# A change to a kernel

A Trainium2 kernel in Tile. Each change is traced through the code before it is run; then its result is given, and at the end why.

## The inputs

From the reference program:

~~~python
D_MODEL = 1024
BATCH = 1
SEQ = 1024
DEPTH = 1
EPS = 1e-6
SC_WIDTH = 1024
SC_CONV_WIDTH = 3
SSM_D_INNER = 1024
SSM_HEADDIM = 64
SSM_HEADS = SSM_D_INNER // SSM_HEADDIM
SSM_GROUPS = 4
SSM_HPG = SSM_HEADS // SSM_GROUPS
SSM_STATE = 128
SSM_CONV_WIDTH = 4
SSM_CHUNK = 128
SSM_CONV_DIM = SSM_D_INNER + 2 * SSM_GROUPS * SSM_STATE
GLA_HEADS = 4
GLA_KEY_DIM = D_MODEL // 2
GLA_VAL_DIM = D_MODEL
GLA_HEAD_K = GLA_KEY_DIM // GLA_HEADS
GLA_HEAD_V = GLA_VAL_DIM // GLA_HEADS
GLA_GATE_RANK = 16
GLA_GATE_NORMALIZER = 16.0
GLA_CHUNK = 64
N_BRANCHES = 3
D_FF = 4 * D_MODEL
SPLIT_SIZES = (
    SC_WIDTH, SC_WIDTH, SC_WIDTH,
    SSM_D_INNER, SSM_CONV_DIM, SSM_HEADS,
    GLA_KEY_DIM, GLA_KEY_DIM, GLA_VAL_DIM, GLA_VAL_DIM, GLA_GATE_RANK,
    N_BRANCHES * D_MODEL,
)
IN_WIDTH = 12320
kernel_name = "hybrid_conv_ssd_gla_block"
_drawn_inputs = setup_inputs
def setup_inputs(seed: int = 0) -> dict:
    key = jax.random.key(seed)
    ks = jax.random.split(key, 24)
    f32 = jnp.float32
    def nrm(k, shape, scale):
        return jax.random.normal(k, shape, f32) * scale
    dt0 = jnp.exp(jax.random.uniform(ks[7], (DEPTH, SSM_HEADS), f32, math.log(1e-3), math.log(1e-1)))
    return {
        "x": nrm(ks[0], (BATCH, SEQ, D_MODEL), 1.0),
        "norm_mix_w": 1.0 + nrm(ks[1], (DEPTH, D_MODEL), 0.02),
        "w_in": nrm(ks[2], (DEPTH, D_MODEL, IN_WIDTH), D_MODEL ** -0.5),
        "conv_a_w": nrm(ks[3], (DEPTH, SC_CONV_WIDTH, SC_WIDTH), SC_CONV_WIDTH ** -0.5),
        "w_out_a": nrm(ks[4], (DEPTH, SC_WIDTH, D_MODEL), SC_WIDTH ** -0.5),
        "ssm_conv_w": nrm(ks[5], (DEPTH, SSM_CONV_WIDTH, SSM_CONV_DIM), SSM_CONV_WIDTH ** -0.5),
        "ssm_conv_b": nrm(ks[6], (DEPTH, SSM_CONV_DIM), 0.02),
        "ssm_dt_bias": dt0 + jnp.log(-jnp.expm1(-dt0)),
        "ssm_a_log": jnp.log(jax.random.uniform(ks[8], (DEPTH, SSM_HEADS), f32, 1.0, 16.0)),
        "ssm_d": 1.0 + nrm(ks[9], (DEPTH, SSM_HEADS), 0.1),
        "ssm_norm_w": 1.0 + nrm(ks[10], (DEPTH, SSM_D_INNER), 0.02),
        "w_out_ssm": nrm(ks[11], (DEPTH, SSM_D_INNER, D_MODEL), SSM_D_INNER ** -0.5),
        "gla_w_gk2": nrm(ks[12], (DEPTH, GLA_GATE_RANK, GLA_KEY_DIM), GLA_GATE_RANK ** -0.5),
        "gla_b_gk": nrm(ks[13], (DEPTH, GLA_KEY_DIM), 0.1),
        "gla_norm_w": 1.0 + nrm(ks[14], (DEPTH, GLA_HEAD_V), 0.02),
        "w_out_gla": nrm(ks[15], (DEPTH, GLA_VAL_DIM, D_MODEL), GLA_VAL_DIM ** -0.5),
        "w_o": nrm(ks[16], (DEPTH, D_MODEL, D_MODEL), D_MODEL ** -0.5),
        "norm_mlp_w": 1.0 + nrm(ks[17], (DEPTH, D_MODEL), 0.02),
        "w_mlp_up": nrm(ks[18], (DEPTH, D_MODEL, D_FF), D_MODEL ** -0.5),
        "w_mlp_down": nrm(ks[19], (DEPTH, D_FF, D_MODEL), D_FF ** -0.5),
        "norm_f_w": 1.0 + nrm(ks[20], (D_MODEL,), 0.02),
    }
def setup_inputs(seed=0):
    import zlib
    import numpy as np
    out = dict(_drawn_inputs(seed))
    spreads = {}
    factors = {'ssm_conv_b': 4.13,
     'ssm_norm_w': 6.615,
     'gla_b_gk': 4.717,
     'gla_norm_w': 8.0,
     'norm_mlp_w': 3.618,
     'norm_f_w': 2.96}
    for name, (base, spread) in spreads.items():
        noise = np.random.default_rng([zlib.crc32(name.encode()), seed]).standard_normal(out[name].shape)
        drawn = base * np.exp(spread * noise) if base else spread * noise
        out[name] = __import__('jax').numpy.asarray(drawn.astype(out[name].dtype))
    for name, factor in factors.items():
        out[name] = (out[name] * factor).astype(out[name].dtype)
    return out
~~~

## The kernel

This version passes the check below. Parts that the changes do not touch are left out, as marked.

~~~python
from contextlib import ExitStack
import numpy as np
import concourse.bass as bass
import concourse.tile as tile
from concourse import mybir
from concourse._compat import with_exitstack
F32 = mybir.dt.float32
F32R = mybir.dt.float32r
U32 = mybir.dt.uint32
AF = mybir.ActivationFunctionType
ALU = mybir.AluOpType
PSUM = bass.MemoryType.PSUM
DRAM = bass.MemoryType.DRAM
P = 128
D = 1024
T = 1024
KT = D // P
H = 512
EPS = 1e-6
N_FF = 32
XS, BM, CM, QQ, KK, GATE0 = 0, 8, 12, 16, 20, 24
N_PLAIN = 6
PAIR_A, PAIR_AB, PAIR_GATE, PAIR_Z, PAIR_G = 0, 8, 12, 21, 25
C_NMIX, C_CA, C_CS, C_CB, C_D, C_SN, C_GB, C_GN, C_NM, C_NF, C_DTB, C_ALOG = (
    0, 8, 32, 96, 112, 120, 128, 132, 134, 142, 150, 151)
N_COLS = 152
@with_exitstack
def hybrid_block_kernel(ctx: ExitStack, tc: tile.TileContext, xT, w_in, w_v, w_pair, w_gk2, w_small, w_out, w_o,
                        w_up, w_dn, cols, ident, causal, place, outT):
    nc = tc.nc
    V, S, G, PE = nc.vector, nc.scalar, nc.gpsimd, nc.tensor
    const = ctx.enter_context(tc.tile_pool(name="const", bufs=1))
    dram = ctx.enter_context(tc.tile_pool(name="dram", bufs=1, space=DRAM))
    wp = ctx.enter_context(tc.tile_pool(name="wp", bufs=1))
    psums = ExitStack()
    psg = psums.enter_context(tc.tile_pool(name="psg", bufs=4, space=PSUM))
    pss = psums.enter_context(tc.tile_pool(name="pss", bufs=4, space=PSUM))
    uid = [0]
    def nm(s):
        uid[0] += 1
        return f"{s}_{uid[0]}"
    def small_psum():
        return pss.tile([P, H], F32, tag="s", name=nm("ps"))
    col = const.tile([P, N_COLS], F32, name="col")
    nc.sync.dma_start(col, cols)
    def c1(i):
        return col[:, i : i + 1]
    def load_w(src):
        raw = wp.tile([P, H], F32, tag="wf", name=nm("wf"), bufs=7)
        nc.sync.dma_start(raw, src)
        return raw
    def new_w():
        return wp.tile([P, H], F32, tag="wf", name=nm("wt"), bufs=7)
    def split_w(raw, pool=None):
        hi = wp.tile([P, H], F32R, tag="wh", name=nm("wh"), bufs=4)
        S.copy(hi, raw)
        lo = (pool or wp).tile([P, H], F32R, tag="wl", name=nm("wl"), bufs=1 if pool else 3)
        V.tensor_sub(lo, raw, hi.bitcast(F32))
        return hi, lo
    banks = [psg]
    def bank():
        return banks[0].tile([P, H], F32, tag="g", name=nm("pg"))
    def hs(h):
        return slice(h * H, (h + 1) * H)
    def kc(t, k):
        return t[:, k * P : (k + 1) * P]
    def gemm(src, a_hi, a_lo, order=range(KT), halves=None, new=None):
        w = halves or [split_w(load_w(src[i])) for i in range(2)]
        ps = [(new or bank)() for _ in range(2)]
        for n, k in enumerate(order):
            hi, lo = (kc(t, k % 4) for t in w[k // 4])
            for x, a, first, last in ((hi, a_hi, True, False), (hi, a_lo, False, False), (lo, a_hi, False, True)):
                for h in range(2):
                    PE.matmul(ps[h], lhsT=x, rhs=a[k][:, hs(h)], start=(n == 0 and first),
                              stop=(n == len(order) - 1 and last))
        return ps
    def strassen(src, ops, cc):
        def product(ps, w, op, start):
            hi, lo = split_w(w)
            for k in range(4):
                a_hi, a_lo = op[k]
                for n, (x, a) in enumerate(((hi, a_hi), (hi, a_lo), (lo, a_hi))):
                    PE.matmul(ps, lhsT=kc(x, k), rhs=a, start=(start and k == 0 and n == 0), stop=(k == 3 and n == 2),
                              skip_group_check=True)
        a11, a12, s4, a22, s1, n2, s3 = ops
        b11, b12, b21, b22 = (load_w(src[i]) for i in range(4))
        t1, t2 = new_w(), new_w()
        p1, p3 = bank(), bank()
        m1, w7, u4 = (cc.tile([P, H], F32, tag=n, name=nm(n), bufs=2) for n in ("m1", "w7", "u4"))
        product(p1, b11, a11, True)
        V.tensor_sub(t1, b12, b11)
        S.copy(m1, p1)
        V.tensor_sub(b12, b22, b12)
        product(p3, b12, s3, True)
        yield
        V.tensor_sub(t2, t1, b22)
        p2, p4 = bank(), bank()
        product(p2, t2, n2, True)
        V.tensor_tensor(m1, p2, m1, ALU.add)
        V.tensor_tensor(w7, p3, m1, ALU.add)
        product(p4, t1, s1, True)
        product(p1, b21, a12, False)
        V.tensor_add(b21, b21, t2)
        V.tensor_tensor(u4, p4, w7, ALU.add)
        yield
        product(p3, b21, a22, True)
        product(p4, b22, s4, False)
        V.tensor_tensor(w7, p3, w7, ALU.add)
        V.tensor_tensor(m1, p4, m1, ALU.add)
        yield p1, m1, w7, u4
    def split(src, hi, lo, scale=None):
        if scale is None:
            S.copy(hi, src)
            V.tensor_sub(lo, src, hi.bitcast(F32))
        else:
            S.activation(hi, src, AF.Copy, scale=scale)
            V.scalar_tensor_tensor(lo, src, scale, hi.bitcast(F32), ALU.mult, ALU.subtract)
    def a_sums(fa, fb, s1, n2, s3, s4, new, sa=None, sb=None):
        t = new()
        V.tensor_sub(t, fa[:, hs(0)], fa[:, hs(1)])
# ... lines 121 to 137 left out
    rbc = const.tile([P, T], F32, name="rbc")
    onesd = const.tile([P, P], F32, name="onesd")
    G.memset(onesd, 1.0 / D)
    ones256 = const.tile([P, P], F32, name="ones256")
    G.memset(ones256, 1.0 / 256.0)
    epsc = const.tile([P, 1], F32, name="epsc")
    G.memset(epsc, EPS)
    ms_d = dram.tile([4, T], F32, name="ms_d")
    rs_d = dram.tile([4, T], F32, name="rs_d")
    yr_d = {b: dram.tile([KT, P, T], F32, name=f"yr_d{b}") for b in (0, 2)}
    y_d = [dram.tile([KT, P, T], F32, name=f"y_d{b}") for b in range(3)]
    g_d = dram.tile([3 * KT, 2, P, H], F32, name="g_d")
    acum_d = dram.tile([16, T], F32, name="acum_d")
    ea_d = dram.tile([16, T], F32, name="ea_d")
    ap = ctx.enter_context(tc.tile_pool(name="ap", bufs=1))
    def parts(pool, tag):
        return ([pool.tile([P, T], F32R, tag=f"{tag}h{k}", name=nm(f"{tag}h")) for k in range(KT)],
                [pool.tile([P, T], F32R, tag=f"{tag}l{k}", name=nm(f"{tag}l")) for k in range(KT)])
    xh, xl = parts(ap, "a")
    def mean_rows(ps, ones, t):
        for h in range(2):
            PE.matmul(ps[32 * h : 32 * h + 32], lhsT=ones[:, 0:32], rhs=t[:, hs(h)], start=True, stop=True)
    stage = ExitStack()
    pp = stage.enter_context(tc.tile_pool(name="pp", bufs=1, side="right"))
    def wide(name):
        return pp.tile([P, T], F32, tag="w", name=nm(name), bufs=2)
    mw = ExitStack()
    mc = mw.enter_context(tc.tile_pool(name="mc", bufs=1))
    sp = mw.enter_context(tc.tile_pool(name="sp", bufs=1))
    p0s = ExitStack()
    p0 = p0s.enter_context(tc.tile_pool(name="p0", bufs=1, side="right"))
    x0 = [p0.tile([P, T], F32, name=f"x0_{k}") for k in range(KT)]
    wsm = sp.tile([P, KT, 32], F32, tag="st", name="wsm", bufs=2)
    ps = small_psum()
    ready = const.tile([P, 1], F32, name="ready")
    S.activation(ready, epsc, AF.Exp)
    for _ in range(8):
# ... lines 175 to 183 left out
    for k in range(KT):
        sq = sp.tile([P, T], F32, tag="ce" if k % 4 else "mt", name=nm("sq"), bufs=3)
# ... lines 186 to 193 left out
    for h, ps in enumerate((ps, small_psum())):
        for n, sq in enumerate(sums):
            PE.matmul(ps, lhsT=onesd, rhs=sq[:, hs(h)], start=(n == 0), stop=(n == 1))
        S.activation(rbc[:, hs(h)], ps, AF.Sqrt, bias=epsc)
        V.reciprocal(rbc[:, hs(h)], rbc[:, hs(h)])
    def plain_proj(src, out, new=None, **kw):
        ps = gemm(src, xh, xl, new=new, **kw)
        for h in range(2):
            V.tensor_tensor(out[:, hs(h)], ps[h], rbc[:, hs(h)], ALU.mult)
    def in_proj(j, out, func=AF.Copy, scale=1.0):
        ps = gemm(w_in[j], xh, xl)
        for h in range(2):
            S.activation(out[:, hs(h)], ps[h], func, scale=scale)
        return ps
    idn = mc.tile([P, P], F32, name="idn")
    nc.sync.dma_start(idn, ident)
    cmask = mc.tile([P, P], U32, name="cmask")
    nc.sync.dma_start(cmask, causal.bitcast(U32))
    wgk = mc.tile([P, H], F32R, name="wgk")
# ... lines 213 to 215 left out
    gkx = mc.tile([P, T], F32R, name="gkx")
    G.memset(gkx.bitcast(F32), 0.0)
    gmask = mc.tile([P, H], F32, name="gmask")
    G.memset(gmask, 1.0)
    G.memset(gmask.rearrange("p (n l) -> p n l", l=P)[:, :, 0:1], 0.0)
    def sums(out, src):
        for h in range(2):
            V.tensor_tensor_scan(out[:, hs(h)], gmask, src[:, hs(h)], 0.0, ALU.mult, ALU.add)
    dtT = mc.tile([P, KT, 16], F32, name="dtT")
    weT = mc.tile([P, KT, 16], F32, name="weT")
    acT = mc.tile([P, KT, 16], F32, name="acT")
    decs = mc.tile([P, KT, 16], F32, name="decs")
    def late(tag, n=T):
        return lp.tile([P, n], F32, tag=tag, name=nm(tag))
    def ch(t, c):
        return t[:, c * P : (c + 1) * P]
    def dt_part(raw):
        for r in (32, 64, 96):
            S.copy(gkx[r : r + 16], raw[r : r + 16])
        gkl = sp.tile([P, T], F32R, tag="ce", name="gkl", bufs=3)
        V.tensor_sub(gkl[64:80], raw[64:80], gkx[64:80].bitcast(F32))
        S.copy(gkx[64:80], gkl[64:80].bitcast(F32))
        raw = raw[0:16]
        V.tensor_scalar(raw, raw, col[0:16, C_DTB : C_DTB + 1], None, ALU.add)
        al = col[0:16, C_ALOG : C_ALOG + 1].broadcast_to([16, P])
        ps = small_psum()
# ... lines 242 to 244 left out
        tmp = sp.tile([P, KT, KT, 16], F32, tag="mt", name="dt_tmp", bufs=3)
# ... lines 246 to 251 left out
        S.activation(e, e, AF.Exp, scale=-1.0)
        V.tensor_scalar(u, e, 1.0, None, ALU.add)
        S.activation(lu, u, AF.Ln)
        S.activation(iu, lu, AF.Exp, scale=-1.0)
# ... lines 256 to 262 left out
    def dt_sums(ad):
        ps = small_psum()
# ... lines 265 to 268 left out
        S.activation(decs, tot, AF.Exp, scale=256.0)
# ... lines 270 to 272 left out
        rows = [sp.tile([P, T], F32, tag="mt", name=nm("rows"), bufs=3)[0:16] for _ in range(2)]
# ... lines 274 to 282 left out
    def conv_rest(j, pre, out):
        cw = C_CS + 4 * j
        for i in range(1, 4):
            V.scalar_tensor_tensor(out[:, i:T], pre[:, 0 : T - i], c1(cw + 3 - i), out[:, i:T], ALU.mult, ALU.add)
        S.activation(pre, out, AF.Tanh)
        V.scalar_tensor_tensor(out, pre, 1.0, out, ALU.add, ALU.mult)
    def conv4(j, out):
        pre = wide("pre")
        src = in_proj(j, pre)
        cw = C_CS + 4 * j
        for h in range(2):
            S.activation(out[:, hs(h)], src[h], AF.Identity, scale=c1(cw + 3), bias=c1(C_CB + j))
        conv_rest(j, pre, out)
    def conv4_plain(j, pre, out):
        cw = C_CS + 4 * j
        S.activation(out, pre, AF.Identity, scale=c1(cw + 3), bias=c1(C_CB + j))
        conv_rest(j, pre, out)
    def bc_tiles():
        return [sp.tile([P, T], F32, tag=f"a{2 + i}", name=nm("bT")) for i in range(2)]
    def ssd_group(g, bT, cT, xs):
        cb = sp.tile([P, KT, P], F32, tag="b0", name=nm("cb"))
        btok = sp.tile([P, KT, P], F32, tag="b1", name=nm("btok"))
        xdt = lp.tile([P, KT, 256], F32, tag="c0", name=nm("xdt"))
        xwe = lp.tile([P, KT, 256], F32, tag="c1", name=nm("xwe"))
# ... lines 307 to 330 left out
        for q in range(4):
# ... lines 332 to 338 left out
            for i in range(2):
# ... lines 340 to 345 left out
                else:
                    tmp = sp.tile([P, 256], F32, tag="tmp", name=nm("tmp"), bufs=2)
# ... lines 348 to 350 left out
        for t in range(2):
            mts = []
            eb = sp.tile([P, T], F32, tag="ce", name=nm("eb"), bufs=3)
            for r in range(2):
                hd = 4 * g + 2 * t + r
                nc.sync.dma_start(eb[64 * r : 64 * r + 64], ea_d[hd : hd + 1, :].broadcast_to([64, T]))
                bc = sp.tile([P, T], F32, tag="bc", name=nm("bc"), bufs=2)
                nc.sync.dma_start(bc, acum_d[hd : hd + 1, :].broadcast_to([P, T]))
                mt = sp.tile([P, KT, P], F32, tag="mt", name=nm("mt"), bufs=3)
# ... lines 360 to 382 left out
    def gla_head(hd):
        def t4r(tag, bufs, name):
            return (lp if tag in "qk" else sp).tile([P, T], F32R, tag=tag, name=nm(name), bufs=bufs)
# ... lines 386 to 389 left out
        e, m, gc = (sp.tile([P, T], F32, tag="mt", name=nm(n), bufs=3) for n in ("e", "m", "gc"))
# ... lines 391 to 395 left out
        S.activation(e, e, AF.Exp, scale=-1.0)
        S.activation(e, e, AF.Ln, bias=1.0)
        V.tensor_sub(m, m, e)
        sums(gc, m)
        def blk(t):
            return t.rearrange("p (b l) -> p b l", l=P)
        g3 = blk(gc)
        dec = sp.tile([P, KT], F32, tag="dec", name=nm("dec"))
        S.activation(dec, g3[:, :, P - 1], AF.Exp, scale=1.0 / 16.0)
        V.tensor_tensor(blk(m), g3, g3[:, :, 63:64].broadcast_to([P, KT, P]), ALU.subtract)
        S.activation(e, m, AF.Exp, scale=1.0 / 16.0)
        S.activation(m, m, AF.Exp, scale=-1.0 / 16.0)
        qi, ke = (sp.tile([P, T], F32, tag="ce", name=nm(n), bufs=3) for n in ("qi", "ke"))
        S.activation(qi, gc, AF.Exp, scale=1.0 / 16.0)
        V.tensor_tensor(blk(ke), g3[:, :, P - 1 : P].broadcast_to([P, KT, P]), g3, ALU.subtract)
        S.activation(ke, ke, AF.Exp, scale=1.0 / 16.0)
# ... lines 412 to 415 left out
        vh = lp.tile([P, KT, 256], F32R, tag="c0", name=nm("vh"))
        vl = lp.tile([P, KT, 256], F32R, tag="c1", name=nm("vl"))
# ... lines 418 to 430 left out
        sb = sp.tile([P, KT, P], F32, tag="b0", name=nm("sb"))
# ... lines 432 to 438 left out
        sh, sl = t4r("mt", 3, "sh"), t4r("mt", 3, "sl")
# ... lines 440 to 448 left out
        def prod3(out, a, b, start, stop):
            for n, (x, y) in enumerate(((a[0], b[0]), (a[0], b[1]), (a[1], b[0]))):
                PE.matmul(out, lhsT=x, rhs=y, start=(start and n == 0), stop=(stop and n == 2))
        o = [sp.tile([P, 4, 256], F32, tag="bc", name=nm("o"), bufs=2) for _ in range(2)]
        ss = sp.tile([P, KT], F32, tag="ss", name=nm("ss"))
        prev = ph = None
        for b2 in range(4):
            po = small_psum()
            pk = small_psum()
            for b in (2 * b2, 2 * b2 + 1):
# ... lines 459 to 465 left out
                if b < KT - 1:
                    st = sp.tile([P, 256], F32, tag="st", name=nm("st"), bufs=2)
# ... lines 468 to 472 left out
                    ph = [sp.tile([P, 256], F32R, tag="st" + t, name=nm("st" + t), bufs=2) for t in "hl"]
# ... lines 474 to 476 left out
            for b in (2 * b2, 2 * b2 + 1):
                junk = sp.tile([P, 256], F32, tag="tmp", name=nm("junk"), bufs=2)
                S.activation(junk, o[b // 4][:, b % 4, :], AF.Square, accum_out=ss[:, b : b + 1])
        S.activation(ss, ss, AF.Sqrt, bias=epsc, scale=1.0 / 256.0)
# ... lines 481 to 483 left out
        for t in range(2):
            ot = sp.tile([P, T], F32, tag="ce", name=nm("ot"), bufs=3)
# ... lines 486 to 491 left out
    def gate_plain(j):
        gt = wide("gt")
        in_proj(GATE0 + j, gt, AF.Tanh, scale=0.5)
        for h in range(2):
            nc.gpsimd.dma_start(g_d[j][h], gt[:, hs(h)])
    dt_raw = sp.tile([P, T], F32, tag="b0", name="dt_raw")
    pres = [wide("pre0"), wide("pre1")] + [sp.tile([P, T], F32, tag="bc", name=nm("pre"), bufs=2) for _ in range(2)]
# ... lines 499 to 509 left out
    placed = sp.tile([P, P], F32, tag="tmp", name="placed", bufs=2)
    nc.sync.dma_start(placed, place)
    strips = sp.tile([P, T], F32, tag="b1", name="strips")
    for h in range(2):
        ps = small_psum()
# ... lines 515 to 520 left out
        ps = small_psum()
        PE.matmul(ps, lhsT=placed, rhs=strips[:, hs(h)], start=True, stop=True)
# ... lines 523 to 532 left out
        split(x0[k], xh[k], xl[k], scale=c1(C_NMIX + k))
    p0s.close()
    lp = mw.enter_context(tc.tile_pool(name="lp", bufs=1, side="right", reuse_waits="tile"))
# ... lines 536 to 550 left out
    for j in range(N0, N_PLAIN):
        gate_plain(j)
    mw.close()
    psums.close()
    psb = ctx.enter_context(tc.tile_pool(name="psb", bufs=8, space=PSUM, reuse_waits="tile"))
    banks[0] = psb
    bp = ctx.enter_context(tc.tile_pool(name="bp", bufs=1, reuse_waits="tile"))
    def s_ops(pool, tag):
        ops = []
        for i in range(3):
            t = [[pool.tile([P, T], F32R, tag=f"{tag}{c}{3 * n + i}", name=nm("so")) for n in range(2)] for c in "hl"]
            ops.append([tuple(t[c][k // 2][:, hs(k % 2)] for c in range(2)) for k in range(4)])
        return ops
    order = (6, 7, 0, 1, 2, 3, 4, 5)
    with tc.tile_pool(name="xb", bufs=1, reuse_waits="tile") as xb:
# ... lines 566 to 570 left out
        ops = (a11, a12, s4, a22, s1, n2, s3)
        def row(name):
            return xb.tile([P, T], F32, tag="r", name=nm(name), bufs=6)
        def piece():
            return xb.tile([P, H], F32, tag="w7", name=nm("st"), bufs=2)
# ... lines 576 to 582 left out
        def gate_done(i, c):
            first = wide("g0")[:, hs(0)]
            for (h, n), src in zip(((1, 1), (0, 1), (1, 0), (0, 0)), (c[3], c[1], c[2], c[0])):
                dst = first if (h, n) == (0, 0) else src
                S.activation(dst, src, AF.Tanh, scale=0.5)
                nc.gpsimd.dma_start(g_d[N_PLAIN + 2 * i + n][h], dst)
        us = {}
        def a_done(j, c):
            c00, c01, c10, c11 = c
            p, u = row("p"), row("u")
            V.tensor_tensor(p[:, hs(0)], c00, c01, ALU.mult)
            V.tensor_tensor(p[:, hs(1)], c10, c11, ALU.mult)
            cw = C_CA + 3 * j
            S.activation(u, p, AF.Copy, scale=c1(cw + 2))
            for t in range(1, 3):
                V.scalar_tensor_tensor(u[:, t:T], p[:, 0 : T - t], c1(cw + 2 - t), u[:, t:T], ALU.mult, ALU.add)
            us[j] = u
        def ab_done(i, c):
            for h in range(2):
                for n in range(2):
                    u = us[2 * i + n]
                    V.tensor_tensor(u[:, hs(h)], c[2 * h + n], u[:, hs(h)], ALU.mult)
            for n in range(2):
                nc.gpsimd.dma_start(y_d[1][2 * i + n], us.pop(2 * i + n))
        def silu_times(b, i, c):
            rows = [row("yr") for _ in range(2)]
            for n in range(2):
                nc.sync.dma_start(rows[n], yr_d[b][2 * i + n])
            first = wide("z0")[:, hs(0)]
            for (h, n), src in zip(((1, 1), (0, 1), (1, 0), (0, 0)), (c[3], c[1], c[2], c[0])):
                dst = first if (h, n) == (0, 0) else src
                y = rows[n][:, hs(h)]
                V.scalar_tensor_tensor(y, src, 0.5, y, ALU.mult, ALU.mult)
                S.activation(dst, src, AF.Tanh, scale=0.5)
                V.scalar_tensor_tensor(y, dst, 1.0, y, ALU.add, ALU.mult)
            return rows
        def z_done(g, c):
# ... lines 620 to 624 left out
            def norm():
# ... lines 626 to 630 left out
                ms = xb.tile([P, KT], F32, tag="ms", name=nm("ms"), bufs=2)
# ... lines 632 to 640 left out
            later.append(norm)
        def g_done(hd, c):
            y = silu_times(2, hd, c)
            for n in range(2):
                nc.gpsimd.dma_start(y_d[2][2 * hd + n], y[n])
# ... lines 646 to 653 left out
        steps = [strassen(w_pair[at + i], ops, xb) for at, _, i in todo]
        next(steps[0])
        for n, (_, done, i) in enumerate(todo):
# ... lines 657 to 663 left out
        early = [row("ye") for _ in range(6)]
        for k, t in zip(order, early):
            nc.sync.dma_start(t, y_d[0][k])
        first_y = parts(bp, "b")
        for k, t in zip(order, early):
            split(t, first_y[0][k], first_y[1][k])
    mp = ctx.enter_context(tc.tile_pool(name="mp", bufs=1, reuse_waits="tile"))
    merged = [mp.tile([P, T], F32, tag=f"m{j}", name=nm("mg")) for j in range(KT)]
    with tc.tile_pool(name="yb", bufs=1, reuse_waits="tile") as yb:
        def piece():
            return yb.tile([P, H], F32, tag="gt", name=nm("gt"), bufs=3)
        for n, (b, pool, tag) in enumerate(((0, bp, "b"), (2, ap, "a"), (1, bp, "b"))):
            hi, lo = first_y if n == 0 else parts(pool, tag)
            for k in order[6:] if n == 0 else order:
                raw = wide("yr")
                nc.sync.dma_start(raw, y_d[b][k])
# ... lines 680 to 693 left out
        x2 = [mp.tile([P, T], F32, tag=f"m{j}", name=nm("x2")) for j in range(KT)]
# ... lines 695 to 700 left out
        ops = (a11, a12, s4, a22, s1, n2, s3)
        def residual(j, ps):
            xt = wide("xt")
            nc.sync.dma_start(xt, xT[j])
            for h in range(2):
                V.scalar_tensor_tensor(x2[j][:, hs(h)], ps[h], 0.5, xt[:, hs(h)], ALU.mult, ALU.add)
        def operands(j):
            split(x2[j], h2[j], l2[j], scale=c1(C_NM + j))
        def square(j, first):
            if first:
                S.activation(rbc, x2[j], AF.Square)
            else:
                sq = wide("sq")
                S.activation(sq, x2[j], AF.Square)
                G.tensor_tensor(rbc, rbc, sq, ALU.add)
# ... lines 716 to 719 left out
        last = (3, 7)
        ps = {j: [bank() for _ in range(2)] for j in last}
# ... lines 722 to 730 left out
        def x2_sums(k, s1_too, new):
            a_sums(x2[k], x2[k + 4], s1[k] if s1_too else None, n2[k], s3[k], s4[k], new, c1(C_NM + k), c1(C_NM + k + 4))
        for k in range(3):
            x2_sums(k, False, piece)
        for j in last:
            residual(j, ps[j])
        for j in last:
            operands(j)
        for j in last:
            square(j, False)
    stage.close()
    with tc.tile_pool(name="fb", bufs=1, reuse_waits="tile") as fb:
        n_pairs = N_FF // 2
        def fpiece(tag, n=H):
            return fb.tile([P, H], F32, tag=tag, name=nm(tag), bufs=1 if tag == "g0" else 2)[:, 0:n]
        def up_plain(i):
            c = [gemm(None, h2, l2, (0, 4, 1, 5, 2, 6, 3, 7), [split_w(load_w(w_up[i][n + m])) for m in (0, 2)])
                 for n in range(2)]
            return c[0][0], c[1][0], c[0][1], c[1][1]
        def up_done(c, last=False):
            pool, tag = (bp, "b") if last else (ap, "a")
            g_hi, g_lo = ([pool.tile([P, T], F32R, tag=f"{tag}{t}{6 + n}", name=nm("g" + t)) for n in range(2)]
                          for t in "hl")
            for (h, n), src in zip(((1, 1), (0, 1), (1, 0), (0, 0)), (c[3], c[1], c[2], c[0])):
                dst = src if src.tensor.name.startswith(("m1", "w7", "u4")) else fpiece("g0")
                S.activation(dst, src, AF.Relu)
                S.activation(dst, dst, AF.Square)
                split(dst, g_hi[n][:, hs(h)], g_lo[n][:, hs(h)])
            return g_hi, g_lo
        def down(i, g_hi, g_lo, pieces):
            for jj in range(4):
                hi, lo = split_w(load_w(w_dn[i][jj]))
                for c2 in range(2):
                    j = 2 * jj + c2
                    ps = [bank() for _ in pieces]
                    for k in range(2):
                        cs = slice(k * 256 + c2 * P, k * 256 + c2 * P + P)
                        for m, (w, g) in enumerate(((hi, g_hi), (hi, g_lo), (lo, g_hi))):
                            for p, t in zip(ps, pieces):
                                PE.matmul(p[:, 0 : t.stop - t.start], lhsT=w[:, cs], rhs=g[k][:, t],
                                          start=(k == 0 and m == 0), stop=(k == 1 and m == 2))
                    for p, t in zip(ps, pieces):
                        V.tensor_tensor(x2[j][:, t], p[:, 0 : t.stop - t.start], x2[j][:, t], ALU.add)
        def last_norm(t, tail):
            n = t.stop - t.start
            ssum = fpiece("u4", n)
            sqs = []
            for j in range(KT):
                sq = fpiece("m1", n) if j else ssum
                S.activation(sq, x2[j][:, t], AF.Square)
                sqs.append(sq)
                if 0 < j < KT - 2:
                    G.tensor_tensor(ssum, ssum, sq, ALU.add)
                yield
            ps = bank()[:, 0:n]
            for m, sq in enumerate((ssum, *sqs[-2:])):
                PE.matmul(ps, lhsT=onesd, rhs=sq, start=(m == 0), stop=(m == 2))
            sd = fpiece("w7", n)
            V.tensor_tensor(sd, ps, rbc[:, t], ALU.add)
            S.activation(sd, sd, AF.Sqrt)
            V.reciprocal(sd, sd)
            yield
            for j in range(KT):
                if j % 2 == 0:
                    res = bp.tile([P, 2, H], F32, tag=f"bh{j // 2}", name=nm("res"))[:, :, 0:n]
                if tail:
                    S.activation(x2[j][:, t], x2[j][:, t], AF.Copy, scale=c1(C_NF + j))
                    (G if j % 3 == 1 else V).tensor_tensor(res[:, j % 2], x2[j][:, t], sd, ALU.mult)
                else:
                    V.scalar_tensor_tensor(res[:, j % 2], x2[j][:, t], c1(C_NF + j), sd, ALU.mult, ALU.mult)
                if j % 2:
                    nc.sync.dma_start(outT[j - 1 : j + 1, :, t].rearrange("j p t -> p j t"), res)
                yield
        steps = {i: strassen(w_up[i], ops, fb) for i in range(1, n_pairs)}
        plain = up_plain(0)
        for k in range(4):
            if k == 3:
                news = ["m1", "w7", "u4"]
                x2_sums(k, True, lambda: fpiece(news.pop(0)))
            else:
                t, t1 = fpiece("m1"), fpiece("w7")
                S.activation(t, x2[k + 4][:, hs(1)], AF.Copy, scale=c1(C_NM + k + 4))
                V.scalar_tensor_tensor(t1, x2[k][:, hs(1)], c1(C_NM + k), t, ALU.mult, ALU.add)
                split(t1, *s1[k])
        g = up_done(plain)
        for h in range(2):
            ps = bank()
            PE.matmul(ps, lhsT=onesd, rhs=rbc[:, hs(h)], start=True, stop=True)
            V.tensor_scalar(rbc[:, hs(h)], ps, EPS, None, ALU.add)
        for j in range(KT):
            (G if j % 2 else V).tensor_tensor(x2[j], x2[j], rbc, ALU.mult)
        for i in range(1, n_pairs - 1):
            for _ in range(3):
                c = next(steps[i])
            down(i - 1, *g, (slice(0, H), slice(H, T)))
            if i == 1:
                V.scalar_tensor_tensor(rbc, rbc, EPS, rbc, ALU.mult, ALU.mult)
            g = up_done(c)
        i = n_pairs - 1
        for _ in range(3):
            c = next(steps[i])
        gs = (g, up_done(c, last=True))
        wt = [[ap.tile([P, T], F32R, tag=f"a{t}{q}", name=nm("wd")) for q in range(4)] for t in "hl"]
        for n in range(8):
            split(load_w(w_dn[i - 1 + n // 4][n % 4]), *(wt[m][n // 2][:, hs(n % 2)] for m in range(2)))
        pieces = (slice(0, H), slice(H, H + 256), slice(H + 256, T))
        before = iter(())
        for n, t in enumerate(pieces):
            norm = last_norm(t, n == len(pieces) - 1)
            for j in range(KT):
                ps = bank()[:, 0 : t.stop - t.start]
                for part, (g_hi, g_lo) in enumerate(gs):
                    w = 4 * part + j // 2
                    hi, lo = (wt[m][w // 2] for m in range(2))
                    for k in range(2):
                        at = (w % 2) * H + k * 256 + (j % 2) * P
                        for m, (x, a) in enumerate(((hi, g_hi), (hi, g_lo), (lo, g_hi))):
                            PE.matmul(ps, lhsT=x[:, at : at + P], rhs=a[k][:, t], start=(part == 0 and k == 0 and m == 0),
                                      stop=(part == 1 and k == 1 and m == 2))
                V.tensor_tensor(x2[j][:, t], ps, x2[j][:, t], ALU.add)
                next(norm)
                if j:
                    next(before, None)
                    if j > 3:
                        next(before, None)
            before = norm
        for _ in before:
            pass
def _tiles(w):
    n = w.shape[1] // P
    return np.ascontiguousarray(w.reshape(2, 4, P, n, P).transpose(3, 0, 2, 1, 4)).reshape(n, 2, P, H)
def _pairs(w):
    n = w.shape[1] // (2 * P)
    return np.ascontiguousarray(w.reshape(2, 4, P, n, 2, P).transpose(3, 0, 4, 2, 1, 5)).reshape(n, 4, P, H)
def _columns(v):
    return v.reshape(-1, P).T
# ... lines 867 to 913 left out
def kernel(**inputs):
    import concourse.bacc as bacc
    from concourse.bass_utils import run_bass_kernel_spmd
    arrays = _layout({n: np.asarray(a) for n, a in inputs.items()})
    nc = bacc.Bacc("TRN2", target_bir_lowering=False, num_devices=1)
    aps = [nc.dram_tensor(f"in_{n}_dram", a.shape, F32, kind="ExternalInput").ap() for n, a in arrays.items()]
    out = nc.dram_tensor("out_dram", (KT, P, T), F32, kind="ExternalOutput").ap()
    with tile.TileContext(nc) as tc:
        hybrid_block_kernel(tc, *aps, out)
    r = run_bass_kernel_spmd(nc, [{f"in_{n}_dram": a for n, a in arrays.items()}], core_ids=[0])
    return np.ascontiguousarray(np.asarray(r.results[0]["out_dram"]).reshape(D, T).T).reshape(1, T, D)
~~~

## The check

Each version is built for the chip and then run in the instruction-level simulator with its race detector on. The run must end, and the outputs must be finite and agree with the reference within bounds. A version can fail by a data race, a semaphore race, a deadlock, NaN or inf, wrong values, a read of memory that it has not written, or a refusal by the build. The simulator fills memory that was never written with NaN and refuses most reads of bytes that still belong to an earlier tile. Tile gives a tile its slot at its first write; tiles of one tag take their slots in the order in which the code first writes them, while other ready work may be reordered; a deadlock over slots is found when the kernel is built.

## Change 1, to the kernel above

~~~diff
--- before.py
+++ after.py
@@ -149,7 +149,10 @@
     g_d = dram.tile([3 * KT, 2, P, H], F32, name="g_d")
     acum_d = dram.tile([16, T], F32, name="acum_d")
     ea_d = dram.tile([16, T], F32, name="ea_d")
-    ap = ctx.enter_context(tc.tile_pool(name="ap", bufs=1))
+    hd = [dram.tile([7, P, 4 * H], F32, name=f"hd{g}") for g in range(4)]
+    x2_d = dram.tile([KT, P, T], F32, name="x2_d")
+    early_pools = ExitStack()
+    ap = early_pools.enter_context(tc.tile_pool(name="ap", bufs=1))
     def parts(pool, tag):
         return ([pool.tile([P, T], F32R, tag=f"{tag}h{k}", name=nm(f"{tag}h")) for k in range(KT)],
                 [pool.tile([P, T], F32R, tag=f"{tag}l{k}", name=nm(f"{tag}l")) for k in range(KT)])
@@ -554,7 +557,7 @@
     psums.close()
     psb = ctx.enter_context(tc.tile_pool(name="psb", bufs=8, space=PSUM, reuse_waits="tile"))
     banks[0] = psb
-    bp = ctx.enter_context(tc.tile_pool(name="bp", bufs=1, reuse_waits="tile"))
+    bp = early_pools.enter_context(tc.tile_pool(name="bp", bufs=1, reuse_waits="tile"))
     def s_ops(pool, tag):
         ops = []
         for i in range(3):
@@ -667,7 +670,7 @@
         first_y = parts(bp, "b")
         for k, t in zip(order, early):
             split(t, first_y[0][k], first_y[1][k])
-    mp = ctx.enter_context(tc.tile_pool(name="mp", bufs=1, reuse_waits="tile"))
+    mp = early_pools.enter_context(tc.tile_pool(name="mp", bufs=1, reuse_waits="tile"))
     merged = [mp.tile([P, T], F32, tag=f"m{j}", name=nm("mg")) for j in range(KT)]
     with tc.tile_pool(name="yb", bufs=1, reuse_waits="tile") as yb:
         def piece():
@@ -739,69 +742,33 @@
         for j in last:
             square(j, False)
     stage.close()
+    n_pairs = N_FF // 2
+    A11, A12, A22, S3, S1, N2, S4 = range(7)
     with tc.tile_pool(name="fb", bufs=1, reuse_waits="tile") as fb:
-        n_pairs = N_FF // 2
-        def fpiece(tag, n=H):
-            return fb.tile([P, H], F32, tag=tag, name=nm(tag), bufs=1 if tag == "g0" else 2)[:, 0:n]
+        def fpiece(tag):
+            return fb.tile([P, H], F32, tag=tag, name=nm(tag), bufs=1 if tag == "g0" else 2)
         def up_plain(i):
             c = [gemm(None, h2, l2, (0, 4, 1, 5, 2, 6, 3, 7), [split_w(load_w(w_up[i][n + m])) for m in (0, 2)])
                  for n in range(2)]
             return c[0][0], c[1][0], c[0][1], c[1][1]
-        def up_done(c, last=False):
-            pool, tag = (bp, "b") if last else (ap, "a")
-            g_hi, g_lo = ([pool.tile([P, T], F32R, tag=f"{tag}{t}{6 + n}", name=nm("g" + t)) for n in range(2)]
-                          for t in "hl")
-            for (h, n), src in zip(((1, 1), (0, 1), (1, 0), (0, 0)), (c[3], c[1], c[2], c[0])):
-                dst = src if src.tensor.name.startswith(("m1", "w7", "u4")) else fpiece("g0")
-                S.activation(dst, src, AF.Relu)
-                S.activation(dst, dst, AF.Square)
-                split(dst, g_hi[n][:, hs(h)], g_lo[n][:, hs(h)])
-            return g_hi, g_lo
-        def down(i, g_hi, g_lo, pieces):
-            for jj in range(4):
-                hi, lo = split_w(load_w(w_dn[i][jj]))
-                for c2 in range(2):
-                    j = 2 * jj + c2
-                    ps = [bank() for _ in pieces]
-                    for k in range(2):
-                        cs = slice(k * 256 + c2 * P, k * 256 + c2 * P + P)
-                        for m, (w, g) in enumerate(((hi, g_hi), (hi, g_lo), (lo, g_hi))):
-                            for p, t in zip(ps, pieces):
-                                PE.matmul(p[:, 0 : t.stop - t.start], lhsT=w[:, cs], rhs=g[k][:, t],
-                                          start=(k == 0 and m == 0), stop=(k == 1 and m == 2))
-                    for p, t in zip(ps, pieces):
-                        V.tensor_tensor(x2[j][:, t], p[:, 0 : t.stop - t.start], x2[j][:, t], ALU.add)
-        def last_norm(t, tail):
-            n = t.stop - t.start
-            ssum = fpiece("u4", n)
-            sqs = []
-            for j in range(KT):
-                sq = fpiece("m1", n) if j else ssum
-                S.activation(sq, x2[j][:, t], AF.Square)
-                sqs.append(sq)
-                if 0 < j < KT - 2:
-                    G.tensor_tensor(ssum, ssum, sq, ALU.add)
-                yield
-            ps = bank()[:, 0:n]
-            for m, sq in enumerate((ssum, *sqs[-2:])):
-                PE.matmul(ps, lhsT=onesd, rhs=sq, start=(m == 0), stop=(m == 2))
-            sd = fpiece("w7", n)
-            V.tensor_tensor(sd, ps, rbc[:, t], ALU.add)
-            S.activation(sd, sd, AF.Sqrt)
-            V.reciprocal(sd, sd)
-            yield
-            for j in range(KT):
-                if j % 2 == 0:
-                    res = bp.tile([P, 2, H], F32, tag=f"bh{j // 2}", name=nm("res"))[:, :, 0:n]
-                if tail:
-                    S.activation(x2[j][:, t], x2[j][:, t], AF.Copy, scale=c1(C_NF + j))
-                    (G if j % 3 == 1 else V).tensor_tensor(res[:, j % 2], x2[j][:, t], sd, ALU.mult)
-                else:
-                    V.scalar_tensor_tensor(res[:, j % 2], x2[j][:, t], c1(C_NF + j), sd, ALU.mult, ALU.mult)
-                if j % 2:
-                    nc.sync.dma_start(outT[j - 1 : j + 1, :, t].rearrange("j p t -> p j t"), res)
-                yield
-        steps = {i: strassen(w_up[i], ops, fb) for i in range(1, n_pairs)}
+        def up_done(i, c):
+            blk = [None] * 4
+            for n in (3, 1, 2, 0):
+                blk[n] = c[n] if c[n].tensor.name.startswith(("m1", "w7", "u4")) else fpiece("g0")
+                S.activation(blk[n], c[n], AF.Relu)
+                S.activation(blk[n], blk[n], AF.Square)
+            b11, b12, b21, b22 = blk
+            sa, sb = (ap.tile([P, T], F32, tag=f"a{t}{6 + i % 2}", name=nm("sh")) for t in "hl")
+            at = slice((i % 4) * H, (i % 4 + 1) * H)
+            V.tensor_sub(sa[:, hs(0)], b11, b21)
+            V.tensor_add(sa[:, hs(1)], b21, b22)
+            V.tensor_sub(sb[:, hs(0)], b11, sa[:, hs(1)])
+            V.tensor_add(sb[:, hs(1)], b12, sb[:, hs(0)])
+            to = hd[i // 4]
+            for n, t in ((A22, b22), (A12, b12), (A11, b11)):
+                nc.gpsimd.dma_start(to[n][:, at], t)
+            for n, t in ((S3, sa), (N2, sb)):
+                nc.gpsimd.dma_start(to[n : n + 2, :, at].rearrange("n p t -> p n t"), t.rearrange("p (n t) -> p n t", n=2))
         plain = up_plain(0)
         for k in range(4):
             if k == 3:
@@ -812,50 +779,171 @@
                 S.activation(t, x2[k + 4][:, hs(1)], AF.Copy, scale=c1(C_NM + k + 4))
                 V.scalar_tensor_tensor(t1, x2[k][:, hs(1)], c1(C_NM + k), t, ALU.mult, ALU.add)
                 split(t1, *s1[k])
-        g = up_done(plain)
+        steps = {i: strassen(w_up[i], ops, fb) for i in range(1, n_pairs)}
+        next(steps[1])
+        up_done(0, plain)
         for h in range(2):
             ps = bank()
             PE.matmul(ps, lhsT=onesd, rhs=rbc[:, hs(h)], start=True, stop=True)
             V.tensor_scalar(rbc[:, hs(h)], ps, EPS, None, ALU.add)
-        for j in range(KT):
-            (G if j % 2 else V).tensor_tensor(x2[j], x2[j], rbc, ALU.mult)
-        for i in range(1, n_pairs - 1):
-            for _ in range(3):
-                c = next(steps[i])
-            down(i - 1, *g, (slice(0, H), slice(H, T)))
-            if i == 1:
-                V.scalar_tensor_tensor(rbc, rbc, EPS, rbc, ALU.mult, ALU.mult)
-            g = up_done(c)
-        i = n_pairs - 1
-        for _ in range(3):
-            c = next(steps[i])
-        gs = (g, up_done(c, last=True))
-        wt = [[ap.tile([P, T], F32R, tag=f"a{t}{q}", name=nm("wd")) for q in range(4)] for t in "hl"]
-        for n in range(8):
-            split(load_w(w_dn[i - 1 + n // 4][n % 4]), *(wt[m][n // 2][:, hs(n % 2)] for m in range(2)))
-        pieces = (slice(0, H), slice(H, H + 256), slice(H + 256, T))
-        before = iter(())
-        for n, t in enumerate(pieces):
-            norm = last_norm(t, n == len(pieces) - 1)
-            for j in range(KT):
-                ps = bank()[:, 0 : t.stop - t.start]
-                for part, (g_hi, g_lo) in enumerate(gs):
-                    w = 4 * part + j // 2
-                    hi, lo = (wt[m][w // 2] for m in range(2))
-                    for k in range(2):
-                        at = (w % 2) * H + k * 256 + (j % 2) * P
-                        for m, (x, a) in enumerate(((hi, g_hi), (hi, g_lo), (lo, g_hi))):
-                            PE.matmul(ps, lhsT=x[:, at : at + P], rhs=a[k][:, t], start=(part == 0 and k == 0 and m == 0),
-                                      stop=(part == 1 and k == 1 and m == 2))
-                V.tensor_tensor(x2[j][:, t], ps, x2[j][:, t], ALU.add)
-                next(norm)
-                if j:
-                    next(before, None)
-                    if j > 3:
-                        next(before, None)
-            before = norm
-        for _ in before:
-            pass
+        for i in range(1, n_pairs):
+            next(steps[i])
+            if i + 1 < n_pairs:
+                next(steps[i + 1])
+            up_done(i, next(steps[i]))
+            if i <= KT:
+                j = i - 1
+                V.tensor_tensor(x2[j], x2[j], rbc, ALU.mult)
+                nc.gpsimd.dma_start(x2_d[j], x2[j])
+        V.scalar_tensor_tensor(rbc, rbc, EPS, rbc, ALU.mult, ALU.mult)
+    early_pools.close()
+    with (tc.tile_pool(name="da", bufs=1, reuse_waits="tile") as da,
+          tc.tile_pool(name="db", bufs=1, reuse_waits="tile") as db,
+          tc.tile_pool(name="dc", bufs=1, reuse_waits="tile") as dc,
+          tc.tile_pool(name="dd", bufs=1, reuse_waits="tile") as dd):
+        def quad(tag, dtype=F32, bufs=1, pool=da):
+            return pool.tile([P, 4, H], dtype, tag=tag, name=nm(tag), bufs=bufs)
+        cc = {n: quad(n) for n in ("c11", "c12", "c21", "c22", "u")}
+        for h, r in ((0, 1), (1, 2)):
+            for n in range(2):
+                nc.sync.dma_start(cc[f"c{r}{n + 1}"],
+                                  x2_d.rearrange("(j n) p t -> n p j t", n=2)[n][:, :, hs(h)])
+        def operand(g, r, m):
+            raw = quad("st", bufs=2, pool=db)
+            nc.sync.dma_start(raw, hd[g][r].rearrange("p (k t) -> p k t", k=4))
+            hi, lo = (quad(f"o{t}{m % 2}", F32R, pool=db) for t in "hl")
+            S.copy(hi, raw)
+            V.tensor_sub(lo, raw, hi.bitcast(F32))
+            return [(hi[:, k], lo[:, k]) for k in range(4)]
+        def product(ps, w, op, start):
+            hi = wp.tile([P, H], F32R, tag="wh", name=nm("wh"), bufs=4)
+            S.copy(hi.rearrange("p (k c) -> p k c", k=4), w)
+            lo = wp.tile([P, H], F32R, tag="wl", name=nm("wl"), bufs=3)
+            V.tensor_sub(lo.rearrange("p (k c) -> p k c", k=4), w, hi.bitcast(F32).rearrange("p (k c) -> p k c", k=4))
+            for k in range(4):
+                a_hi, a_lo = op[k]
+                for n, (x, a) in enumerate(((hi, a_hi), (hi, a_lo), (lo, a_hi))):
+                    PE.matmul(ps, lhsT=kc(x, k), rhs=a, start=(start and k == 0 and n == 0), stop=(k == 3 and n == 2),
+                              skip_group_check=True)
+            return hi, lo
+        def add(name, jj, ps):
+            V.tensor_tensor(cc[name][:, jj], ps, cc[name][:, jj], ALU.add)
+        def last_norm(ps, at):
+            sd = dc.tile([P, H], F32, tag="sd", name=nm("sd"), bufs=2)[:, 0 : at.stop - at.start]
+            V.tensor_tensor(sd, ps, rbc[:, at], ALU.add)
+            S.activation(sd, sd, AF.Sqrt)
+            V.reciprocal(sd, sd)
+            return sd.unsqueeze(1).broadcast_to([P, 4, at.stop - at.start])
+        n_groups = 4
+        for g in range(n_groups):
+            final = g == n_groups - 1
+            raw = []
+            for jj in range(4):
+                raw.append(quad("wr", bufs=6, pool=dd))
+                nc.sync.dma_start(raw[jj], w_dn[4 * g : 4 * g + 4, jj].rearrange("k p c -> p k c"))
+            b11, b12, b21, b22 = ([t[:, :, n * P : (n + 1) * P] for t in raw] for n in range(4))
+            op = operand(g, A11, 0)
+            pa = [bank() for _ in range(4)]
+            for jj in range(4):
+                product(pa[jj], b11[jj], op, True)
+                if g:
+                    add("u", jj, pa[jj])
+                else:
+                    S.copy(cc["u"][:, jj], pa[jj])
+            op = operand(g, A12, 1)
+            for jj in range(4):
+                product(pa[jj], b21[jj], op, False)
+                add("c11", jj, pa[jj])
+            op = operand(g, N2, 2)
+            pb = [bank() for _ in range(4)]
+            t2 = []
+            for jj in range(4):
+                V.tensor_sub(b11[jj], b12[jj], b11[jj])
+                t2.append(da.tile([P, 4, P], F32, tag="t2", name=nm("t2"), bufs=4))
+                V.tensor_sub(t2[jj], b11[jj], b22[jj])
+                product(pb[jj], t2[jj], op, True)
+                V.tensor_add(b21[jj], b21[jj], t2[jj])
+                add("u", jj, pb[jj])
+            op = operand(g, S1, 3)
+            pa = [bank() for _ in range(4)]
+            for jj in range(4):
+                product(pa[jj], b11[jj], op, True)
+                add("c22", jj, pa[jj])
+            if final:
+                for n in ("c12", "c21", "c22"):
+                    V.tensor_tensor(cc[n], cc[n], cc["u"], ALU.add)
+            op = operand(g, S4, 4)
+            for jj in range(4):
+                product(pa[jj], b22[jj], op, False)
+                V.tensor_sub(b12[jj], b22[jj], b12[jj])
+                add("c12", jj, pa[jj])
+            op = operand(g, S3, 5)
+            pb = [bank() for _ in range(4)]
+            for jj in range(4):
+                product(pb[jj], b12[jj], op, True)
+                add("c22", jj, pb[jj])
+            if not final:
+                op = operand(g, A22, 6)
+                for jj in range(4):
+                    product(pb[jj], b21[jj], op, False)
+                    add("c21", jj, pb[jj])
+        op = operand(n_groups - 1, A22, 6)
+        w = []
+        for jj in range(4):
+            hi = wp.tile([P, H], F32R, tag="wh", name=nm("wh"), bufs=4)
+            S.copy(hi.rearrange("p (k c) -> p k c", k=4), b21[jj])
+            lo = da.tile([P, H], F32R, tag=f"fl{jj}", name=nm("fl"))
+            V.tensor_sub(lo.rearrange("p (k c) -> p k c", k=4), b21[jj], hi.bitcast(F32).rearrange("p (k c) -> p k c", k=4))
+            w.append((hi, lo))
+        def by_weight(x, n, part=slice(0, H)):
+            for jj in range(4):
+                S.activation(x[:, jj, part], x[:, jj, part], AF.Copy, scale=c1(C_NF + 2 * jj + n))
+        def finish(x, n, part, at, sd):
+            V.tensor_tensor(x[:, :, part], x[:, :, part], sd, ALU.mult)
+            nc.sync.dma_start(outT.rearrange("(j n) p t -> n p j t", n=2)[n][:, :, at], x[:, :, part])
+        sq = [quad("sqa"), quad("sqb", pool=dc), quad("st", bufs=2, pool=db)]
+        for t, n in zip(sq, ("c11", "c12", "c22")):
+            S.activation(t, cc[n], AF.Square)
+        G.tensor_tensor(sq[0], sq[0], sq[1], ALU.add)
+        for t in (sq[0], sq[2]):
+            G.tensor_tensor(t[:, 0:2], t[:, 0:2], t[:, 2:4], ALU.add)
+        for n in range(2):
+            by_weight(cc[f"c1{n + 1}"], n)
+        by_weight(cc["c22"], 1)
+        def first_half():
+            ps = bank()
+            for n in range(2):
+                PE.matmul(ps, lhsT=onesd, rhs=sq[0][:, n], start=(n == 0), stop=(n == 1))
+            sd = last_norm(ps, hs(0))
+            for n in range(2):
+                finish(cc[f"c1{n + 1}"], n, slice(0, H), hs(0), sd)
+        c21 = cc["c21"]
+        for part in (slice(0, 256), slice(256, H)):
+            at = slice(H + part.start, H + part.stop)
+            mean = bank()[:, 0:256]
+            for n in range(2):
+                PE.matmul(mean, lhsT=onesd, rhs=sq[2][:, n, part], start=(n == 0), stop=False)
+            before = None
+            for jj in range(4):
+                for k in range(4):
+                    a_hi, a_lo = op[k]
+                    for n, (x, a) in enumerate(((w[jj][0], a_hi), (w[jj][0], a_lo), (w[jj][1], a_hi))):
+                        PE.matmul(pb[jj][:, part], lhsT=kc(x, k), rhs=a[:, part], start=False, stop=(k == 3 and n == 2),
+                                  skip_group_check=True)
+                x = c21[:, jj, part]
+                V.tensor_tensor(x, pb[jj][:, part], x, ALU.add)
+                sqj = dc.tile([P, 256], F32, tag="sqj", name=nm("sqj"), bufs=2)
+                S.activation(sqj, x, AF.Square)
+                S.activation(x, x, AF.Copy, scale=c1(C_NF + 2 * jj))
+                if before is not None:
+                    PE.matmul(mean, lhsT=onesd, rhs=before, start=False, stop=False)
+                before = sqj
+            PE.matmul(mean, lhsT=onesd, rhs=before, start=False, stop=True)
+            if part.start == 0:
+                first_half()
+            sd = last_norm(mean, at)
+            finish(c21, 0, part, at, sd)
+            finish(cc["c22"], 1, part, at, sd)
 def _tiles(w):
     n = w.shape[1] // P
     return np.ascontiguousarray(w.reshape(2, 4, P, n, P).transpose(3, 0, 2, 1, 4)).reshape(n, 2, P, H)
~~~

### Trace

1. Hunks in order.
 - DRAM tiles: `hd` is four tiles of [7, 128, 2048] and `x2_d` is [8, 128, 1024]. `ap` moves into `early_pools`.
 - `bp` and `mp` move into `early_pools`.
 - `fpiece` loses its width argument. `up_done` no longer splits each block. It holds four blocks, forms `sa`/`sb` in ap tags `ah6`, `al6`, `ah7`, `al7`, and stores seven operands to `hd`. `down`, the old `last_norm` and the `steps` line are removed.
 - The up loop calls `next(steps[1])` before `up_done(0, plain)`, then interleaves generators and stores `x2[j]` to `x2_d`.
 - After `early_pools.close()`, pools `da`, `db`, `dc`, `dd` run the down projection as Winograd products over four groups, followed by the final norm.

2. Pool nesting. `fb` closes before `early_pools.close()`, and `mp`, `bp`, `ap` close in the reverse of their opening. `psb` is a PSUM pool and `wp`, `const` lie below. `stage.close()` has already dropped the right-hand pool. This closes.

3. Space of the last phase, in bytes per partition.
 - `da`: five quads 40960, `sqa` 8192, `t2` 4 x 2048 = 8192, `fl0..3` 8192, so 65536.
 - `db`: `st` 2 x 8192, `oh0/oh1/ol0/ol1` 32768, so 49152.
 - `dc`: `sd` 4096, `sqb` 8192, `sqj` 2048, so 14336.
 - `dd`: 6 x 8192 = 49152.
 - `wp`: 7 + 4 + 3 tiles of 2048 = 28672.
 - `const` as printed: 608 + 4096 + 512 + 512 and two single columns, about 5792 with padding.
 The total is 212640, against about 212,800 usable, the roughly 208 KiB the Trainium skill gives on its SBUF page. It fits by about 200 bytes on the printed tiles. Lines 121 to 137 are left out, so a further const tile cannot be excluded, but nothing printed shows one.

4. Algebra of the stored operands. `c[2*h+n]` has h as token half and n as feature half, as `ab_done` reads it. So b11=(T0,K0), b12=(T0,K1), b21=(T1,K0), b22=(T1,K1). `sa` holds b11-b21 (S3) and b21+b22 (S1). `sb` holds b11-S1 (N2) and b12+N2 (S4). The range gives S3=3, S1=4, N2=5, S4=6, so the stores `to[n : n + 2]` land on 3,4 and 5,6. A11=0, A12=1, A22=2 are written singly. Every index is written for each i: i=0 fills columns 0:512 of `hd[0]`, i=7 columns 1536:2048 of `hd[1]`, i=15 the last of `hd[3]`. This closes.

5. Slots in `up_done`. Question: how many blocks of tag `g0` live at once? The line is `blk[n] = c[n] if c[n].tensor.name.startswith(("m1", "w7", "u4")) else fpiece("g0")`, and `fpiece` uses `bufs=1 if tag == "g0" else 2`.
 For i >= 1, `strassen` yields `p1, m1, w7, u4`. Only `p1` is a PSUM tile, so one `g0` is taken, for n=0, last in the order 3, 1, 2, 0. The next call's `g0` waits for that block's subtractions and its A11 store, none of which depends on the later block. That trip closes.

6. The first trip, i=0. `plain = up_plain(0)` returns four outputs of `gemm(None, h2, l2, ...)`. With `new=None`, `gemm` takes `bank()`, whose tiles are named `nm("pg")`. None starts with m1, w7 or u4. All four blocks therefore are `fpiece("g0")`, in the order b22, b12, b21, b11, in one slot.
 In the old `up_done` each such tile was split into `g_hi`/`g_lo` before the next was written, so one slot sufficed. Now every reader comes after the loop.

7. The waits by hand.
 - `S.activation(blk[3], c[3], AF.Relu)` takes the `g0` slot for b22.
 - `S.activation(blk[1], c[1], AF.Relu)` is the first write of b12 and needs the slot, so all accessors of b22 must finish.
 - b22's readers are its A22 store and `V.tensor_add(sa[:, hs(1)], b21, b22)`.
 - That add also reads b21, the third `g0` tile, whose first write must come after b12 has had and released the slot.
 So b12 waits for b22's release, b22's release waits for b21, and b21 waits for b12. Same-tag tiles are written first in code order, so no reordering breaks the ring. A second ring sits behind it: b12 is read by `V.tensor_add(sb[:, hs(1)], b12, sb[:, hs(0)])`, which needs b11, the fourth tile.

8. Could the name test rescue it? The earlier `next(steps[1])` makes its `m1`, `w7`, `u4` tiles for pair 1. The plain outputs were created before it and stay PSUM tiles. No line passes another `new`. The ring stands on every schedule.

9. Remaining places, PSUM. At i=0 the plain outputs hold four banks and `next(steps[1])` two more, 6 of 8. In the down phase `pa` and `pb` hold four each, and each new set of four is written after the old set's `add` reads. For the tail `pb` keeps four banks, `mean` and `ps` take others. This closes.

10. Remaining places, the down algebra. `u` gathers P1+P6; c22 gathers P5 and P7; c12 gathers P5+P3; c21 gathers P7-P4. At the final group u is added to c12, c21 and c22, giving the Winograd outputs. In that group `pa` with S1 is added to c22 before the sum, and S4 and S3 terms after it; addition order is free. The tail needs `pb` to keep P7: it accumulates with `start=False` onto it, and no later `start=True` touches those four banks. The initial loads put token half 0 in c11/c12 and half 1 in c21/c22, matching the output stores.

11. Operands and engines. In the added lines GpSimd is used for SBUF adds and DMA issue only; PSUM reads are on Vector and Scalar, with one PSUM input each. The GpSimd transfers copy without a cast. The `x2_d` stores cover j = 0..7 in trips i = 1..8, before the loads. These close.

12. Weighing. The only certain fault is the `g0` ring of steps 6 and 7, which arises at the first `up_done` and does not depend on values or timing. The thin space margin of step 3 is the secondary doubt. The forecast is that scheduling finds no slot for the second `g0` tile and the build reports a deadlock.

Verdict before the run: it deadlocks (chance of passing: 3 in 100).

### Result

The version deadlocked.

~~~text
DeadlockException: Deadlock detected!
Tile g0_2203_12419 (needed by I-12420, InstActivation from kernel.py::758) is waiting for a slot of tag 'g0' of pool 'fb' (bufs=1); all of that tag's slots are held by g0_2202_12416.
Tile m1_2256_12673 (needed by I-12693, InstTensorCopy from kernel.py::92) is waiting for a slot of tag 'm1' of pool 'fb' (bufs=2); all of that tag's slots are held by m1_2195_12378, m1_2226_12512.
Tile pg_2271_12769 (needed by I-12792, InstMatmult from kernel.py::83) is waiting for a slot of tag 'g' of pool 'psb' (bufs=8); all of that tag's slots are held by pg_2168_12220, pg_2169_12221, pg_2176_12282, pg_2193_12376, pg_2224_12510, pg_2254_12671, pg_2255_12672, pg_2270_12768.
Tile wh_2293_12872 (needed by I-12873, InstTensorCopy from kernel.py::56) is waiting for a slot of tag 'wh' of pool 'wp' (bufs=4); all of that tag's slots are held by wh_2274_12788, wh_2276_12804, wh_2289_12837, wh_2291_12856.
Tile wl_2292_12858 (needed by I-12859, InstTensorTensor from kernel.py::58) is waiting for a slot of tag 'wl' of pool 'wp' (bufs=3); all of that tag's slots are held by wl_2275_12790, wl_2277_12806, wl_2290_12839.
Tile wf_2308_12983 (needed by I-12984, InstDMACopy from kernel.py::50) is waiting for a slot of tag 'wf' of pool 'wp' (bufs=7); all of that tag's slots are held by wf_2250_12665, wf_2251_12667, wf_2279_12824, wf_2280_12826, wf_2281_12828, wt_2282_12830, wt_2283_12831.
If the tiles on a line above must be live at the same time, raise bufs= for their tag or give some of them another tag.
  line 1009, in kernel: with tile.TileContext(nc) as tc:
~~~

## Trying a fix

Step 7 found this ring: g0_2203 is b12, and g0_2202, holding the only slot of tag 'g0' of pool 'fb', is b22. The other waiting lines are consistent with work queued behind it. Trip 0 holds four blocks for its sums and stores. Pool fb has no room for three more `g0` slots, while tags ah7 and al7 wait for trip 1.

~~~diff
--- before.py
+++ after.py
@@ -754,6 +754,11 @@
         def up_done(i, c):
             blk = [None] * 4
+            if i == 0:
+                spare = [ap.tile([P, T], F32, tag=f"a{t}7", name=nm("sp")) for t in "hl"]
             for n in (3, 1, 2, 0):
-                blk[n] = c[n] if c[n].tensor.name.startswith(("m1", "w7", "u4")) else fpiece("g0")
+                if i == 0:
+                    blk[n] = spare[n // 2][:, hs(n % 2)]
+                else:
+                    blk[n] = c[n] if c[n].tensor.name.startswith(("m1", "w7", "u4")) else fpiece("g0")
                 S.activation(blk[n], c[n], AF.Relu)
                 S.activation(blk[n], blk[n], AF.Square)
~~~

The four blocks of trip 0 get separate halves of two 4096-byte tiles, so none waits for another. The old up_done used the same tags at this point, and no pool grows. Trip 1 writes sa and sb into ah7 and al7 only after the blocks' sums and stores, which need nothing from trip 1. The remaining doubt is the down phase, hidden so far: its products have not yet been run. Chance of passing: 85 in 100.

The patched version passed the check.

The pass confirms that the ring is gone and that the down phase, hidden until then, holds under the simulator; the patched version was not run on a chip. The patch cures the fault and keeps the whole change. In trip 1 `sa` and `sb` now wait for trip 0's sums and stores out of `ah7` and `al7`. No other place shows the slip.

## Why change 1 failed

The deciding rule comes from the code and the message: tiles that must be live together need as many slots as there are tiles. Before the change the loop split each block into `g_hi` and `g_lo` before the next block took `g0`, so one slot served even in the first call, where all four blocks come from PSUM tiles.

On a chip. The build stops while the instructions are being ordered, so no program exists and nothing reaches a chip.

The trace in hindsight. The forecast was right. Steps 6 and 7 decided it, and step 8 closed the name test.

Step 10's "c21 gathers P7-P4" holds in Winograd's usual naming, although the code only adds. `V.tensor_add(b21[jj], b21[jj], t2[jj])`, with `t2` holding b12-b11-b22, turns the weight into the negative of the usual T4, so `product(pb[jj], b21[jj], op, False)` puts -P4 onto the S3 product P7.

Step 1 is wrong that the `steps` line is removed: the diff moves it below the loop that follows `plain = up_plain(0)`. Nothing in the verdict rests on this. Step 6's "every reader comes after the loop" leaves out the in-place `AF.Square`, which reads each block inside the loop; the sums and stores that keep the slot held do come after it, so the ring stands.

Step 3's sum recounts to 212640 of about 212,800, leaving about 200 bytes. It rested on printed const tiles, with lines 121 to 137 left out. The patched version passed with the same pools, tags and buffer counts, so the space doubt is closed. That pass also clears the later PSUM and operand places in steps 9 to 11 under the simulator.

To carry over. When a loop that consumed each tile at once is changed to keep all its tiles for later arithmetic, count the tiles of each tag that must be live together, on every kind of input including the first special call, against `bufs`.
